# A change to a kernel

A Trainium2 kernel in raw Bass. Each change is traced through the code before it is run; then its result is given, and at the end why.

## The inputs

From the reference program:

~~~python
D_MODEL = 1024
BATCH = 1
SEQ = 1024
DEPTH = 2
CHUNK = 64
N_MIXERS = 2
EPS = 1e-6
RET_HEADS = 4
RET_QK_DIM = D_MODEL // RET_HEADS
RET_V_DIM = 2 * D_MODEL // RET_HEADS
RET_QK_WIDTH = RET_HEADS * RET_QK_DIM
RET_WIDTH = RET_HEADS * RET_V_DIM
ROPE_BASE = 10000.0
ATT_HEADS = 16
ATT_HEAD_DIM = 2 * D_MODEL // ATT_HEADS
ATT_WIDTH = ATT_HEADS * ATT_HEAD_DIM
LEFT_CHUNKS = 8
BAND = (LEFT_CHUNKS + 1) * CHUNK
MAX_REL = 2 * CHUNK
N_RET_LAYERS = (DEPTH + 1) // 2
N_ATT_LAYERS = DEPTH // 2
DEPTH_2 = 1
POOL_WINDOWS = (2, 4, 8, 16)
POOL_WIDTH = D_MODEL // 2
POOL_GROUP = POOL_WIDTH // len(POOL_WINDOWS)
N_HEADS = 8
QK_NOPE = 64
QK_ROPE = 32
QK_HEAD = QK_NOPE + QK_ROPE
V_HEAD = 64
ATTN_WIDTH = N_HEADS * V_HEAD
Q_LORA = D_MODEL // 4
KV_LORA = D_MODEL // 8
MIX_WIDTH = POOL_WIDTH + ATTN_WIDTH
IN_SPLITS = (POOL_WIDTH, POOL_WIDTH, Q_LORA, KV_LORA, QK_ROPE, ATTN_WIDTH)
IN_WIDTH = sum(IN_SPLITS)
ROPE_THETA = 10000.0
Q_BLOCK = 128
def setup_inputs(seed=0):
    out = dict(first_inputs(seed))
    for name, value in second_inputs(seed + 1).items():
        if name != "x":
            out[name + "_2"] = value
    return out
def setup_inputs(seed=0):
    import zlib
    import numpy as np
    out = dict(_drawn_inputs(seed))
    spreads = {}
    factors = {'att_q_g': 8.0,
     'att_k_g': 8.0,
     'att_rel_bias': 2.772,
     'ada_b_2': 6.256,
     'norm_g_2': 6.959,
     'pool_scale_2': 8.0,
     'g_q_lat_2': 8.0,
     'w_uq_2': 5.587,
     'g_kv_lat_2': 8.0,
     'g_qnorm_2': 8.0,
     'g_knorm_2': 8.0}
    for name, (base, spread) in spreads.items():
        noise = np.random.default_rng([zlib.crc32(name.encode()), seed]).standard_normal(out[name].shape)
        drawn = base * np.exp(spread * noise) if base else spread * noise
        out[name] = __import__('jax').numpy.asarray(drawn.astype(out[name].dtype))
    for name, factor in factors.items():
        out[name] = (out[name] * factor).astype(out[name].dtype)
    return out
~~~

## The kernel

This version passes the check below. Parts that the changes do not touch are left out, as marked.

~~~python
from contextlib import ExitStack
import math
import numpy as np
import concourse.bass as bass
from concourse import mybir
F32 = mybir.dt.float32
F32R = mybir.dt.float32r
I32 = mybir.dt.int32
ALU = mybir.AluOpType
ACT = mybir.ActivationFunctionType
AX = mybir.AxisListType
P = 128
D = 1024
S = 1024
# ... lines 15 to 26 left out
LEFT = 4
# ... lines 28 to 30 left out
LH, LQK, LNOPE, LROPE, LV = 8, 96, 64, 32, 64
# ... lines 32 to 36 left out
TWO_PI = 2.0 * math.pi
C1 = 6.28125
C2 = round((TWO_PI - C1) * 2**20) / 2**20
# ... lines 40 to 46 stand in the diff
for _h in range(4):
    BLOCKS[RQK[_h]] = (32 * _h + 8, "F", None, 256)
    BLOCKS[RV[_h]] = (32 * _h, "T", None, 256)
    BLOCKS[RG[_h]] = (32 * _h + 16, "F", "silu", 256)
    BLOCKS[AV[_h]] = (ATT0 + 40 * _h, "T", None, 256)
    BLOCKS[AQ[_h]] = (ATT0 + 40 * _h + 8, "T", "unit", 256)
    BLOCKS[AK[_h]] = (ATT0 + 40 * _h + 16, "T", "unit", 256)
# ... lines 54 to 58 left out
SILU = [s for s in range(32) if BLOCKS[s][2] == "silu"]
UNIT = [s for s in range(32) if BLOCKS[s][2] == "unit"]
QUADS = ("c11", "c21", "c22", "c12")
# ... lines 62 to 78 stand in the diff
        for c in range(4):
            out[l, c] = len(slots)
            slots += [("O", l, c, k) for k in range(PAIRS[l] // 2)]
    return slots, product, out, up
WSLOTS, PRODUCT, OUT, UP = _ring()
VARIANTS = ("a11", "a12", "a22", "s2", "s3", "s1", "s4")
V_AT = {"a11": 0, "a12": 16, "s3": 32, "s4": 48, "s2": 64, "s1": 80, "a22": 96}
# ... lines 86 to 91 stand in the diff
ADA_BLOCKS = (*range(1, 10), *range(13, 18))
O_EARLY = (4, 5, 4)
L_FIRST = 4
LAST = 2
def raw_load(j, s):
    l = 2 if s >= 28 else 1 if s >= 12 else 0
    return 1 + s + 8 * l
# ... lines 99 to 104 left out
def build_program(nc, t):
    with ExitStack() as ctx:
        def sb(name, shape, dt=F32):
            return ctx.enter_context(nc.sbuf_tensor(name, shape, dt))
# ... lines 109 to 116 left out
        eps = sb("eps", [P, 1])
        ccol = sb("ccol", [P, 5, KD])
        st = sb("st", [P, 192])
        gains = sb("gains", [P, 16])
        qk_rows = sb("qk_rows", [P, 2, LROPE])
        cos2 = sb("cos2", [P, NT, HR])
        sin2 = sb("sin2", [P, NT, HR])
        cols = sb("cols", [P, 3, 2, KD])
        norm_col = sb("norm_col", [P, 3, KD])
# ... lines 126 to 132 stand in the diff
        def place(name, at, shape, dt=F32):
            size = 4 * int(np.prod(shape[1:]))
            assert at * 1024 + size <= ARENA * 1024, (name, at, size)
            with ExitStack() as own:
                if at:
                    own.enter_context(nc.sbuf_tensor(f"below_{name}", [P, int(at * 256)], F32))
                return own.enter_context(nc.sbuf_tensor(name, shape, dt))
        x_hi = {v: place(f"{v}_hi", V_AT[v], [P, 4, 512], F32R) for v in VARIANTS}
        x_lo = {v: place(f"{v}_lo", V_AT[v] + 8, [P, 4, 512], F32R) for v in VARIANTS}
        x_raw = {v: place(f"{v}_raw", at, [P, 4, 512]) for v, at in (
# ... lines 143 to 148 stand in the diff
        raw_second = [place(f"raw_second{i}", at, [P, 1024]) for i, at in enumerate((124, 120))]
        m1_second = [place(f"m1_second{l}", at, [P, 1024]) for l, at in enumerate((186, 186, 196))]
        x_in = place("x_in", 164, [P, 4, D])
        xn = place("xn", 180, [P, 4, D])
        x_first = place("x_first", 64, [P, 4, D])
        ada_first = [place(f"ada_first{n}", at, [P, ADA, 512]) for n, at in enumerate((0, 18, 36, 80))]
        acc_first = place("acc_first", 100, [P, 4, 512])
        ang = place("ang", 186, [P, S])
        turns = place("turns", 190, [P, S])
# ... lines 158 to 164 stand in the diff
        sin = place("sin", 200, [P, S])
        r_q = [place(f"r_q{n}", at, [P, 2, S]) for n, at in enumerate((164, 96))]
        r_k = [place(f"r_k{n}", at, [P, 2, S]) for n, at in enumerate((172, 104))]
# ... lines 168 to 223 left out
        ld = [sem(f"raw_in{j}") for j in range(5)]
        second_in = [sem(f"second_in{i}") for i in range(2)]
        w_rounded, w_split, w_used = sem("w_rounded"), sem("w_split"), sem("w_used")
        sums_done = sem("sums_done")
        m1s_done = sem("m1s_done")
        ev = sem("ev")
        p_silu, p_unit = sem("p_silu"), sem("p_unit")
        u_sums, u_roots = sem("u_sums"), sem("u_roots")
        chain = sem("chain")
        stored = {c: sem(f"stored_{c}") for c in QUADS}
# ... lines 234 to 241 left out
        m_in, m_acc, m_red, m_row, m_st = (
# ... lines 243 to 267 left out
        (l_sums, l_roots, l_latok, l_diff, l_ydone, l_yready, l_lturned, l_lhi, l_llo, l_rcopied,
         l_updone, l_upfree, l_sq, l_rr, l_kchain, l_sdone, l_max, l_neg, l_exp, l_rinv, l_prob,
         l_vhi, l_vfree, l_phi, l_half_ok, l_hturned, l_headhi, l_hlow, l_pdone, l_pevac, l_odone, l_added, l_gated) = (
            sem(n) for n in ("l_sums", "l_roots", "l_latok", "l_diff", "l_ydone", "l_yready",
                             "l_lturned", "l_lhi", "l_llo", "l_rcopied", "l_updone", "l_upfree", "l_sq", "l_rr",
# ... lines 273 to 279 stand in the diff
            return 2 * l + a
        def turn_place(a, k):
            return (k + 4) % 8 if a else k
        TURNED_ACT, TURNED_DVE = ((0, 2, 4, 6), (4, 5, 6, 7, 0, 2, 3)), ((1, 3, 5, 7), (1,))
        def turned_evac(engine, l, a, k):
            if k in TURNED_ACT[a]:
                engine.wait_ge(n_act, 11 * l + 4 * a + TURNED_ACT[a].index(k) + 1)
            else:
                engine.wait_ge(n_dve, 5 * l + 4 * a + TURNED_DVE[a].index(k) + 1)
# ... lines 289 to 301 left out
        def set_of(s, i):
            if s in FIRST_BLOCK[0:3]:
                return (0, 0, 2, 3, 0, 3, 2)[i]
            if s - 1 in FIRST_BLOCK[0:3]:
# ... lines 306 to 314 stand in the diff
            nw = BLOCKS[s][3]
            return banks.rearrange("p b (h n) -> p b h n", h=2)[:, :, :, 0:nw]
# ... lines 317 to 334 stand in the diff
                if i < 2 and s - 1 in FIRST_BLOCK[0:3]:
                    return second_quad(s, i)[:, 2 * j:2 * j + 2]
                return raw_quad(SOURCE[i], s)[:, 2 * j:2 * j + 2]
            if kind[0] == "U":
                if kind[1] < 2:
                    return up_part(raw[R11][:, :], kind[1])
                j, e = (R11, R12, R22)[kind[1] // 2], kind[1] % 2
            else:
                _, l, c, k = kind
# ... lines 344 to 348 left out
        def w_ring(ring, n):
            kind = WSLOTS[n]
# ... lines 351 to 358 left out
            if kind[0] == "P":
                nw = BLOCKS[kind[1]][3]
# ... lines 361 to 414 left out
        QUERY_BANK = (2, 6, 0, 2, 6, 0, 2, 6)
        VALUE_BANK = (4, 5, 7, 4, 5, 7, 6, 7)
# ... lines 417 to 445 left out
        def _(sp):
            def load_raw(j, s):
                k0, nw = (4 if j in (R21, R22) else 0), BLOCKS[s][3]
                c0 = nw if j in (R12, R22) else 0
                w0 = BLOCKS[s][0] + k0
                sp.dma_start(raw_quad(j, s), t["w"][w0:w0 + 4, :, c0:c0 + nw].rearrange("k p n -> p k n"))\
                    .then_inc(ld[j], 16)
            def load_second(l, i):
# ... lines 454 to 456 left out
                nw, w0 = BLOCKS[s][3], BLOCKS[s][0] + 4 * i
                sp.dma_start(second_quad(s, i), t["w"][w0:w0 + 4, :, 0:nw].rearrange("k p n -> p k n"))\
                    .then_inc(second_in[i], 16)
            def load_pair(l, p):
                j, _ = raw_pair(l, p)
                w0 = out_rows(l, p)
                sp.dma_start((raw_mix if l == 2 else raw)[j][:, :].rearrange("p (k n) -> p k n", k=2),
                             t["w"][w0:w0 + 2].rearrange("k p n -> p k n")).then_inc(ld[j], 16)
            def load_up(p):
                j, w0 = (R11, R12, R22)[p], MIX0 + 32 + (4, 0, 2)[p]
                sp.dma_start(raw[j][:, :].rearrange("p (k n) -> p k n", k=2),
                             t["w"][w0:w0 + 2].rearrange("k p n -> p k n")).then_inc(ld[j], 16)
            def next_pair(l, p):
                sp.wait_ge(w_split, OUT[l, 0] + 2 * (p - 4) + 2)
                load_pair(l, p)
            def store(s, quad):
                n = SILU.index(s) if s in SILU else UNIT.index(s) if s in UNIT else None
                kind = BLOCKS[s][2]
# ... lines 475 to 497 stand in the diff
                sp.wait_ge(n_turned, 16 if n < 9 else 32)
                sp.dma_start(ada_c[:, :, :], t["ada"][4 + n]).then_inc(m_in, 16)
            def ada_store(n):
                sp.wait_ge(m_row, n + 1)
                sp.dma_start(t["mod"][4 + n:5 + n], m_rowbuf[0:1, :]).then_inc(m_st, 16)
            def x_load(l, a, b):
                src = t["x"] if l == 0 else t["res"]
                m = 4 * a + b
                sp.dma_start(x_in[:, b], src[m * P:(m + 1) * P, :]).then_inc(x_got[b], 16)
            def x_save(l, a, b):
                m = 4 * a + b
# ... lines 509 to 518 stand in the diff
                        elif l < 2:
                            load_pair(l, p)
                        elif p < 3:
# ... lines 522 to 528 stand in the diff
                    if last and after:
# ... lines 530 to 550 stand in the diff
                        after(5)
                    store(s, "c22")
                    store(s, "c12")
                if after:
                    after(6)
            def gate_load(l):
                sp.wait_ge(m_st, 16 * (6 * l + 2))
                sp.dma_start(gate[:, :], t["mod"][6 * l + 4:6 * l + 6, :].rearrange("a n -> (a n)")
                             .partition_broadcast(P)).then_inc(gate_in, 16)
            def col_load(l):
                sp.wait_ge(m_st, 16 * (6 * l + 2))
# ... lines 562 to 866 left out
        def _(pe):
            def product(out, a_hi_, a_lo_, b_hi_, b_lo_, first, last):
                pe.matmul(out, a_hi_, b_hi_, start=first, stop=False, skip_group_check=True)
                pe.matmul(out, a_hi_, b_lo_, start=False, stop=False, skip_group_check=True)
                return pe.matmul(out, a_lo_, b_hi_, start=False, stop=last, skip_group_check=True)
# ... lines 872 to 883 left out
            def bank_wait(s, i):
                if s in FIRST_BLOCK[0:3]:
                    if i < 4 and s > 0:
                        pe.wait_ge(ev, evicted(s - 1, "c12"))
                    if i == 0 and s > 0:
                        pe.wait_ge(o_free, 16 * FIRST_BLOCK.index(s) - 4)
                    if i == 1:
                        pe.wait_ge(m1s_done, s + 1)
                    if i > 3:
                        pe.wait_ge(ev, evicted(s, ("c11", "u2", "c21")[i - 4]))
                    return
                if s - 1 in FIRST_BLOCK[0:3]:
                    if i == 1:
                        pe.wait_ge(m1s_done, s + 1)
                    elif i in (3, 4, 5):
                        pe.wait_ge(ev, evicted(s - 1, {3: "v", 4: "u3", 5: "c12"}[i]))
                    elif i in (2, 6):
                        pe.wait_ge(ev, evicted(s, {2: "c11", 6: "u2"}[i]))
                    return
                if s - 2 in FIRST_BLOCK[0:3] and i < 4:
                    pe.wait_ge(ev, evicted(s - 1, ("u3", "c21", "v", "c12")[i]))
# ... lines 905 to 911 stand in the diff
                if i == 4:
# ... lines 913 to 919 stand in the diff
                added = i == 1 and s - 1 in FIRST_BLOCK[0:3]
                bank_wait(s, i)
                for j in range(2):
                    n = PRODUCT[s, i] + j
                    pe.wait_ge(w_split, n + 1)
                    if s == FIRST_BLOCK[l]:
                        pe.wait_ge(x_split, split_count(l, v, j))
                    hi, lo = w_ring(w_hi, n), w_ring(w_lo, n)
                    for e in range(2):
# ... lines 929 to 933 left out
                        if (s, i, k) == (11, 6, 2):
                            pe.wait_ge(ev, evicted(11, "c21"))
# ... lines 936 to 939 left out
                        for b in range(2 if kind == "F" else 4):
                            cut = slice(b * P, (b + 1) * P)
                            if kind == "F":
                                mm = product(out[:, b], hi[:, e, cut], lo[:, e, cut], x_hi[v][:, k], x_lo[v][:, k],
                                             k == 0 and not added, k == 3)
                            else:
                                mm = product(out[:, b // 2, b % 2], x_hi[v][:, k, cut], x_lo[v][:, k, cut],
# ... lines 947 to 1340 left out
        def _(act):
            act_links = [0]
            def act_link(ins):
                act_links[0] += 1
                ins.then_inc(act_chain, 1)
# ... lines 1346 to 1352 stand in the diff
                            act.wait_ge(second_in[i], 16 * (FIRST_BLOCK.index(s - 1) + 1))
                    elif j == 0 and i in (0, 1, 6):
                        act.wait_ge(ld[SOURCE[i]], 16 * raw_load(SOURCE[i], s))
                    elif j == 0:
                        act.wait_ge(sums_done, 4 * s + {2: 4, 3: 3, 4: 2, 5: 1}[i])
                elif kind[0] == "U":
                    if kind[1] % 2 == 0:
                        act.wait_ge(ld[(R11, R12, R22)[kind[1] // 2]], 16 * 49)
                else:
                    _, l, q, k = kind
                    slot = q * (PAIRS[l] // 2) + k
                    if slot % 2 == 0:
                        j, count = raw_pair(l, slot // 2)
                        act.wait_ge(ld[j], 16 * count)
                if kind[0] == "U" and kind[1] in (2, 3):
                    act.wait_ge(w_split, product_end(31, 2))
                elif kind[0] == "U":
                    act.wait_ge(w_used, n - RING + 1 - (2 if kind[1] > 3 else 0))
                elif n >= RING:
                    act.wait_ge(w_used, n - RING + 1)
                act.activation(w_ring(w_hi, n), w_source(n), ACT.Copy).then_inc(w_rounded, 1)
            def stats(l, a, b):
                e = 8 * l + 4 * a + b
                src = x_first if l == 0 and a else x_in
# ... lines 1377 to 1384 left out
                act.activation(n_st[:, 1, l, 4 * a + b:4 * a + b + 1], n_st[:, 0, l, 4 * a + b:4 * a + b + 1], ACT.Sqrt,
                               scale=1.0 / D, bias=eps[:, 0:1]).then_inc(n_root, 1)
            def turned(l, a, k):
                act.wait_ge(cols_ready, l + 1)
                act.wait_ge(n_turned, 8 * half_of(l, a) + turn_place(a, k) + 1)
                dst = x_raw[("a11", "a12", "a21", "a22")[2 * a + k // 4]]
                act.activation(dst[:, k % 4], ps[:, 4 + k % 4], ACT.Identity, scale=cols[:, l, 1, k:k + 1],
                               bias=cols[:, l, 0, k:k + 1]).then_inc(n_act, 1)
# ... lines 1393 to 1405 left out
            def o_round_pair(l, a, kp):
                if l == 0:
# ... lines 1408 to 1412 left out
                    for c in range(2):
                        at = 2 * kp + c
                        ins = act.activation(o_hi[0][a][:, at // 4, at % 4], o_raw[0][a][:, at // 4, at % 4], ACT.Identity,
                                             scale=gn_col[:, at:at + 1])
                    ins.then_inc(o_round, 1)
# ... lines 1418 to 1426 left out
                        act.wait_ge(l_gated, 2 * (4 * kp - 5) + a + 1)
                act.activation(o_pair(o_hi[l], l, a, kp), o_pair(o_raw[l], l, a, kp), ACT.Copy).then_inc(o_round, 1)
# ... lines 1429 to 1448 stand in the diff
                    for b in range(3):
                        stats(l, 1, b)
                hi(PRODUCT[s + 1, 0])
                if l:
                    stats(l, 1, 3)
                hi(PRODUCT[s + 1, 0] + 1)
# ... lines 1455 to 1475 left out
                product_slots(s + 1, SECOND_ORDER[2])
            def projections(l, meanwhile=None):
# ... lines 1478 to 1484 stand in the diff
                            elif i > 1:
                                product_slots(s, SECOND_ORDER[i + 1])
                        elif s + 1 < end:
                            product_slots(s + 1, 0)
                        elif l == 2:
# ... lines 1490 to 1498 stand in the diff
                        if i == 6:
                            post(s, "c21")
                        if meanwhile:
                            meanwhile(s, i)
                        if i == 6 and s in ADA_BLOCKS:
                            n = ADA_BLOCKS.index(s)
                            act.wait_ge(m_red, n + 1)
                            if n:
                                act.wait_ge(m_st, 16 * n)
# ... lines 1508 to 1789 left out
        def _(dve):
            links = [0]
            def link(ins):
                links[0] += 1
                ins.then_inc(chain, 1)
                dve.wait_ge(chain, links[0])
            def normalized(l, a, b):
                e = 8 * l + 4 * a + b
                r = n_st[:, 1, l, 4 * a + b:4 * a + b + 1]
                src = x_first if l == 0 and a else x_in
                dve.wait_ge(n_root, e + 1)
                link(dve.reciprocal(r, r))
                dst = x_first if l == 0 and a else xn
                dve.tensor_scalar(dst[:, b], src[:, b], r, None, ALU.mult).then_inc(n_xn, 1)
            def turned(l, a, k):
                dve.wait_ge(n_turned, 8 * half_of(l, a) + turn_place(a, k) + 1)
                dst = x_raw[("a11", "a12", "a21", "a22")[2 * a + k // 4]]
# ... lines 1807 to 1813 left out
            def operand_sum(l, v, c):
                left, op, right = {"s1": ("a21", ALU.add, "a22"), "s2": ("s1", ALU.subtract, "a11"),
# ... lines 1816 to 1822 left out
                dve.tensor_tensor(x_raw[v][:, sl], x_raw[left][:, sl], x_raw[right][:, sl], op).then_inc(x_sums, 1)
            def weight_sum(s, n):
                dst, left, right = WEIGHT_SUMS[n]
                dve.wait_ge(sums_done, 4 * s + n)
                if n == 0:
                    dve.wait_ge(ld[R11], 16 * raw_load(R11, s))
                    dve.wait_ge(ld[R12], 16 * raw_load(R12, s))
                    if s:
                        dve.wait_ge(w_split, product_end(s - 1, 5))
                if n == 1:
                    dve.wait_ge(ld[R22], 16 * raw_load(R22, s))
                if n == 2:
                    dve.wait_ge(w_split, product_end(s, 0))
                if n == 3:
                    if s - 1 in FIRST_BLOCK[0:3]:
                        dve.wait_ge(ld[R21], 16 * raw_load(R21, s))
# ... lines 1839 to 1844 stand in the diff
                    "c21": (2, m1s, u3, None), "c22": (5, u3, u3, None), "v": (5, u2, u2, None),
                    "c12": (6, u2, u2, None)}[what]
                dve.wait_ge(w_used, product_end(s, i))
                if what == "u2" and s in FIRST_BLOCK[0:3]:
                    dve.wait_ge(w_split, product_end(s + 1, 1))
                if what == "u2":
                    base = m1_home(s)
                if free:
                    dve.wait_ge(stored[free], 16 * s)
                if what in ("c11", "u2"):
                    dve.wait_ge(m1s_done, s + 1)
                dve.wait_ge(ev, evicted(s, what) - 1)
                if what == "c11" and s - 1 in FIRST_BLOCK[0:3]:
                    dve.tensor_copy(quad_tile(c11, s), product_banks(s, 1)).then_inc(ev, 1)
                    return
# ... lines 1860 to 1876 stand in the diff
                c = ccol[:, 3 if which == 2 else 0]
                if third == 0:
# ... lines 1879 to 1881 left out
                for k in ((0, 1, 2), (3, 4, 5), (6, 7))[third]:
                    other = ada_c[:, KD] if k == 0 else acc[:, :]
                    ins = dve.scalar_tensor_tensor(acc[:, :], ada_c[:, k], c[:, k:k + 1], other, ALU.mult, ALU.add)
                    if k < KD - 1:
                        link(ins)
                    else:
                        ins.then_inc(m_acc, 1)
            def first_block(l):
# ... lines 1890 to 1918 left out
                evict(s, "c22")
                evict(s, "v")
            def projections(l, meanwhile=None):
# ... lines 1922 to 1936 stand in the diff
                    evict(s, "c11")
# ... lines 1938 to 1968 stand in the diff
                n = 16 * l + 4 * q + b
                cut = slice(512 * c, 512 * c + 512)
                if b == 3:
                    dve.wait_ge(w_used, out_end(l, q))
# ... lines 1973 to 1978 left out
                dve.tensor_tensor(o_tmp[:, n % 2], ps[:, 4 * (q % 2) + b], gate[:, cut], ALU.mult).then_inc(o_free, 1)
# ... lines 1980 to 1982 left out
                dve.tensor_tensor(x_in[:, b, cut], x_in[:, b, cut], o_tmp[:, n % 2], ALU.add).then_inc(o_x, 1)
            def o_split_pair(l, a, kp):
                dve.wait_ge(o_round, o_split_count(l, a, kp))
                if l == 0:
                    for c in range(2):
                        at = 2 * kp + c
                        ins = dve.scalar_tensor_tensor(
# ... lines 1990 to 2457 left out
    bias = np.concatenate([ab.reshape(18, 1, 1, 512), np.zeros((18, P - 1, 1, 512), np.float32)], 1)
# ... lines 2459 to 2491 left out
def kernel(**inputs):
# ... lines 2493 to 2499 left out
    t["res"] = nc.dram_tensor("res", (S, D), F32, kind="Internal").ap()
# ... lines 2501 to 2506 left out
~~~

## The check

Each version is built for the chip and then run in the instruction-level simulator with its race detector on. The run must end, and the outputs must be finite and agree with the reference within bounds. A version can fail by a data race, a semaphore race, a deadlock, NaN or inf, wrong values, a read of memory that it has not written, or a refusal by the build. The simulator fills memory that was never written with NaN and refuses most reads of bytes that still belong to an earlier tile.

## Change 1, to the kernel above

~~~diff
--- before.py
+++ after.py
@@ -40,7 +40,7 @@
 C3 = TWO_PI - C1 - C2
 MAGIC = 1.5 * 2**23
 RQK, RV, RG = (0, 2, 4, 5), (1, 3, 6, 7), (8, 9, 10, 11)
-AV, AQ, AK, AG = (12, 17, 26, 27), (18, 20, 22, 24), (19, 21, 23, 25), (13, 14, 15, 16)
+AV, AQ, AK, AG = (12, 17, 18, 27), (19, 21, 23, 25), (20, 22, 24, 26), (13, 14, 15, 16)
 LU, LAT, LGP, LGA = 28, 29, 30, 31
 FIRST_BLOCK = (0, 12, 28, 32)
 BLOCKS = {}
@@ -62,17 +62,26 @@
 RING = 4
 PAIRS = (32, 32, 16)
 SECOND_ORDER = (0, 1, 4, 3, 2, 5, 6)
+WIDE = AQ
+WIDE_ORDER = (0, 3, 1, 4, 5, 2, 6)
+def wide_of(s):
+    return s if s in WIDE else s - 1 if s - 1 in WIDE else None
 def product_order(l):
     first = FIRST_BLOCK[l]
     second = [(first + 1, i) for i in SECOND_ORDER]
     start = [(first, 0), second[0], (first, 1), second[1]] + [(first, i) for i in range(2, 7)] + second[2:]
-    return start + [(s, i) for s in range(first + 2, FIRST_BLOCK[l + 1]) for i in range(7)]
+    rest = [s for s in range(first + 2, FIRST_BLOCK[l + 1]) if s - 1 not in WIDE]
+    return start + [(s, i) for s in rest for i in (WIDE_ORDER if s in WIDE else range(7))]
 def _ring():
     slots, product, out, up = [], {}, {}, []
     for l in range(3):
         for s, i in product_order(l):
             product[s, i] = len(slots)
-            slots += [("P", s, i, j) for j in range(2)]
+            if s in WIDE:
+                product[s + 1, i] = len(slots)
+                slots += [("W", s, i, k) for k in range(4)]
+            else:
+                slots += [("P", s, i, j) for j in range(2)]
         if l == 2:
             up = [len(slots) + n for n in range(6)]
             slots += [("U", n) for n in range(6)]
@@ -86,6 +95,7 @@
 SUM_ORDER = (("s1", 0), ("s2", 0), ("s1", 1), ("s4", 0), ("s2", 1), ("s3", 0), ("s4", 1), ("s3", 1))
 R11, R12, R21, R22, RX = range(5)
 SOURCE = (R11, R21, R21, R11, R12, RX, R22)
+WIDE_SUMS = (0, 2, 1, 3)
 WEIGHT_SUMS = ((RX, R12, R11), (R12, R22, R12), (R11, R22, RX), (R21, R21, R11))
 A_PIECES = ((0, 0), (1, 0), (0, 1), (1, 1))
 ORDER = (0, 4, 1, 5, 2, 6, 3, 7)
@@ -126,7 +136,7 @@
         gn_col = sb("gn_col", [P, 16])
         n_st = sb("n_st", [P, 2, 3, NT])
         r_st = sb("r_st", [P, 2, RH * NT])
-        u_st = sb("u_st", [P, 2, 4, 8])
+        u_st = (sb("u_st", [P, 2, 4, 8]), r_st[:, :, :].rearrange("p a (q m) -> p a q m", q=4))
         ps = ctx.enter_context(nc.psum_tensor("ps", [P, 8, 512], F32))
         psf = ps[:, :, :].rearrange("p b n -> p (b n)")
         ARENA = 204
@@ -143,6 +153,10 @@
             ("a11", 32), ("a12", 56), ("a21", 40), ("a22", 80), ("s1", 88), ("s2", 48), ("s3", 40), ("s4", 56))}
         m1s, c11, u2, u3 = (place(n, 112 + 4 * k, [P, 1024]) for k, n in enumerate(("m1s", "c11", "u2", "u3")))
         quads = {"c11": c11, "c21": m1s, "c22": u3, "c12": u2}
+        m1s_k, c11_k, u2_k, u3_k = (place(n, at, [P, 1024]) for n, at in (
+            ("m1s_k", 176), ("c11_k", 152), ("u2_k", 180), ("u3_k", 156)))
+        quads_k = {"c11": c11_k, "c21": m1s_k, "c22": u3_k, "c12": u2_k}
+        raw_wide = [place(f"raw_wide{j}", at, [P, 4, 512]) for j, at in enumerate((184, 192, 144, 168, 160))]
         w_hi = place("w_hi", 128, [P, RING, 512], F32R)
         w_lo = place("w_lo", 136, [P, RING, 512], F32R)
         raw = [place(f"raw{j}", 144 + 4 * j, [P, 1024]) for j in range(5)]
@@ -158,7 +172,7 @@
         ada_c = place("ada_c", 164, [P, ADA, 512])
         acc = place("acc", 182, [P, 512])
         m_rowbuf = place("m_rowbuf", 184, [P, 512])
-        u_sq = place("u_sq", 196, [P, 1024])
+        u_sq = place("u_sq", 200, [P, 1024])
         gate = place("gate", 196, [P, D])
         o_tmp = place("o_tmp", 200, [P, 2, 512])
         cos = place("cos", 196, [P, S])
@@ -273,7 +287,7 @@
                              "l_kchain", "l_sdone", "l_max", "l_neg", "l_exp", "l_rinv",
                              "l_prob", "l_vhi", "l_vfree", "l_phi", "l_half_ok", "l_hturned", "l_headhi", "l_hlow", "l_pdone", "l_pevac", "l_odone", "l_added", "l_gated"))
         def product_end(s, i):
-            return PRODUCT[s, i] + 2
+            return PRODUCT[s, i] + (2 if wide_of(s) is None else 4)
         def out_end(l, c):
             return OUT[l, c] + PAIRS[l] // 2
         def half_of(l, a):
@@ -306,9 +320,24 @@
                 return (1, 1, 1, 3, 0, 2, 3)[i]
             return (2 * (s % 2) + (0, 1, 2, 3, 0, 1, 0)[i]) % 4
         EV = {"c11": 1, "u2": 2, "u3": 3, "c21": 4, "c22": 5, "v": 6, "c12": 7}
+        EV_WIDE = {"u2": 1, "c11": 3, "u3": 5, "c22": 7, "c21": 9, "c12": 12}
         def evicted(s, what):
-            return 7 * s + EV[what]
+            w = wide_of(s)
+            if w is None:
+                return 7 * s + EV[what]
+            return 7 * w + EV_WIDE[what] + (0 if s == w else 2 if what == "c12" else 1)
+        def unit_count(s, quad):
+            w = wide_of(s)
+            return 8 * WIDE.index(w) + 2 * ("c11", "c22", "c21", "c12").index(quad) + (s - w) + 1
+        def quad_buf(s, quad):
+            return quads_k[quad] if s - 1 in WIDE else quads[quad]
+        def wide_bank(s, i):
+            return 4 * ((WIDE_ORDER.index(i) + WIDE.index(s) + 1) % 2)
         def product_banks(s, i):
+            w = wide_of(s)
+            if w is not None:
+                b = wide_bank(w, i)
+                return ps[:, b:b + 4, 256 * (s - w):256 * (s - w) + 256]
             banks = ps[:, 2 * set_of(s, i):2 * set_of(s, i) + 2, :]
             if BLOCKS[s][1] == "F":
                 return banks
@@ -317,18 +346,25 @@
         def quad_tile(buf, s):
             if BLOCKS[s][1] == "F":
                 return buf[:, :].rearrange("p (b n) -> p b n", b=2)
+            if wide_of(s) is not None:
+                return buf[:, :].rearrange("p (b n) -> p b n", b=4)
             nw = BLOCKS[s][3]
             return buf[:, 0:4 * nw].rearrange("p (b h n) -> p b h n", b=2, h=2)
         def raw_quad(j, s):
+            w = wide_of(s)
+            if w is not None:
+                return raw_wide[j][:, :, 256 * (s - w):256 * (s - w) + 256]
             return raw[j][:, 0:4 * BLOCKS[s][3]].rearrange("p (k n) -> p k n", k=4)
         def second_quad(s, i):
             return raw_second[i][:, 0:4 * BLOCKS[s][3]].rearrange("p (k n) -> p k n", k=4)
         def m1_home(s):
-            return m1_second[FIRST_BLOCK.index(s - 1)] if s - 1 in FIRST_BLOCK[0:3] else m1s
+            return m1_second[FIRST_BLOCK.index(s - 1)] if s - 1 in FIRST_BLOCK[0:3] else quad_buf(s, "c21")
         def ada_bank(s):
             return 2 * set_of(s, 4 if s - 1 in FIRST_BLOCK[0:3] else 3)
         def w_source(n):
             kind = WSLOTS[n]
+            if kind[0] == "W":
+                return raw_wide[SOURCE[kind[2]]][:, kind[3]]
             if kind[0] == "P":
                 _, s, i, j = kind
                 nw = BLOCKS[s][3]
@@ -475,23 +511,23 @@
                 if kind == "silu":
                     sp.wait_ge(p_silu, 4 * n + QUADS.index(quad) + 1)
                 elif kind == "unit":
-                    sp.wait_ge(p_unit, 4 * n + QUADS.index(quad) + 1)
+                    sp.wait_ge(p_unit, unit_count(s, quad))
                 else:
                     sp.wait_ge(ev, evicted(s, quad))
                 a, c = int(quad[1]) - 1, int(quad[2]) - 1
-                buf = quad_tile(quads[quad], s)
+                buf = quad_tile(quad_buf(s, quad), s)
                 if BLOCKS[s][1] == "F":
                     rows, columns = slice(256 * c, 256 * c + 256), slice(512 * a, 512 * a + 512)
                     src = buf
                 else:
                     nw = BLOCKS[s][3]
                     rows, columns = slice(512 * a, 512 * a + 512), slice(nw * c, nw * c + nw)
-                    src = quads[quad][:, 0:4 * nw].rearrange("p (b n) -> p b n", b=4)
+                    src = quad_buf(s, quad)[:, 0:4 * nw].rearrange("p (b n) -> p b n", b=4)
                 sp.dma_start(rows_of(s)[rows, columns].rearrange("(b p) n -> p b n", p=P), src)\
                     .then_inc(stored[quad], 16)
             def in_memory(s):
                 for quad in QUADS:
-                    sp.wait_ge(stored[quad], 16 * (s + 1))
+                    sp.wait_ge(stored[quad], 16 * (s + (2 if s in WIDE else 1)))
             def ada_load(n):
                 if n:
                     sp.wait_ge(m_acc, n)
@@ -509,10 +545,51 @@
                 sp.wait_ge(o_x, 16 * l + 8 * a + 4 + b + 1)
                 sp.dma_start((t["res"] if l < LAST else t["out"])[m * P:(m + 1) * P, :], x_in[:, b])\
                     .then_inc(x_saved[b], 16)
+            def wide_store(s, quad):
+                for e in range(2):
+                    store(s + e, quad)
+            def wide_load(j, s):
+                for e in range(2):
+                    load_raw(j, s + e)
+            def wide_block(s, early):
+                following = s + 2 in WIDE
+                if s - 1 in UNIT:
+                    wide_store(s - 2, "c21")
+                sp.wait_ge(w_split, product_end(s, 3))
+                if following:
+                    wide_load(R11, s + 2)
+                if s - 1 in UNIT:
+                    wide_store(s - 2, "c12")
+                sp.wait_ge(w_split, product_end(s, 4))
+                if following:
+                    wide_load(R12, s + 2)
+                wide_store(s, "c11")
+                sp.wait_ge(w_split, product_end(s, 2))
+                if following:
+                    wide_load(R21, s + 2)
+                else:
+                    load_raw(R11, s + 2)
+                    load_raw(R12, s + 2)
+                    sp.wait_ge(stored["c11"], 16 * (s + 2))
+                    load_raw(R21, s + 2)
+                wide_store(s, "c22")
+                sp.wait_ge(w_split, product_end(s, 6))
+                if following:
+                    wide_load(R22, s + 2)
+                    return
+                early[s + 2]()
+                sp.wait_ge(stored["c22"], 16 * (s + 2))
+                load_raw(R22, s + 2)
+                wide_store(s, "c21")
+                wide_store(s, "c12")
             def projections(l, early=None, after=None):
                 first, end = FIRST_BLOCK[l], FIRST_BLOCK[l + 1]
                 for s in range(first, end):
                     last = s == end - 1
+                    if s in WIDE:
+                        wide_block(s, early)
+                    if wide_of(s) is not None:
+                        continue
                     def reload(j, p):
                         if not last:
                             load_raw(j, s + 1)
@@ -522,7 +599,7 @@
                             load_up(p)
                     if s - 1 in ADA_BLOCKS:
                         ada_store(ADA_BLOCKS.index(s - 1))
-                    if early and s in early:
+                    if early and s in early and s - 1 not in UNIT:
                         early[s]()
                     if s == 1:
                         late_loads()
@@ -530,21 +607,32 @@
                         after(0)
                         after(1)
                     sp.wait_ge(w_split, product_end(s, 2))
-                    reload(R21, 3)
+                    if s + 1 in WIDE:
+                        sp.wait_ge(m_st, 16 * 14)
+                        wide_load(R11, s + 1)
+                        wide_load(R12, s + 1)
+                        wide_load(R22, s + 1)
+                    else:
+                        reload(R21, 3)
                     store(s, "c11")
                     if last and after:
                         after(2)
                     sp.wait_ge(w_split, product_end(s, 3))
-                    reload(R11, 0)
+                    if s + 1 not in WIDE:
+                        reload(R11, 0)
                     if last and after:
                         after(3)
                     sp.wait_ge(w_split, product_end(s, 4))
-                    reload(R12, 1)
+                    if s + 1 in WIDE:
+                        wide_load(R21, s + 1)
+                    else:
+                        reload(R12, 1)
                     if last and after:
                         after(4)
                     store(s, "c21")
                     sp.wait_ge(w_split, product_end(s, 6))
-                    reload(R22, 2)
+                    if s + 1 not in WIDE:
+                        reload(R22, 2)
                     if s + 1 in ADA_BLOCKS:
                         ada_load(ADA_BLOCKS.index(s + 1))
                     if last and after:
@@ -905,7 +993,9 @@
                     if i == 0 and s - 1 in ADA_BLOCKS:
                         pe.wait_ge(m_row, ADA_BLOCKS.index(s - 1) + 1)
                     return
-                if i < 4:
+                if i < 4 and s - 1 in UNIT:
+                    pe.wait_ge(ev, evicted(s - 1, ("c21", "c21", "c12", "c12")[i]))
+                elif i < 4:
                     pe.wait_ge(ev, evicted(s - 1, ("c21", "u2", "c12", "v")[i]))
                 if i == 1 and s - 1 in ADA_BLOCKS:
                     pe.wait_ge(m_row, ADA_BLOCKS.index(s - 1) + 1)
@@ -913,7 +1003,28 @@
                     pe.wait_ge(m1s_done, s + 1)
                 if i > 4:
                     pe.wait_ge(ev, evicted(s, "c11" if i == 5 else "u3"))
+            def wide_product(s, i):
+                v, b0 = VARIANTS[i], wide_bank(s, i)
+                if i == 0:
+                    pe.wait_ge(ev, evicted(s - 1, "c21"))
+                elif i == 3:
+                    pe.wait_ge(ev, evicted(s - 1, "c12"))
+                elif i == 1:
+                    pe.wait_ge(m1s_done, s + 2)
+                else:
+                    pe.wait_ge(ev, evicted(s + 1, {4: "u2", 5: "c11", 2: "u3", 6: "c22"}[i]))
+                for k in range(4):
+                    n = PRODUCT[s, i] + k
+                    pe.wait_ge(w_split, n + 1)
+                    for b in range(4):
+                        cut = slice(b * P, (b + 1) * P)
+                        mm = product(ps[:, b0 + b], x_hi[v][:, k, cut], x_lo[v][:, k, cut], w_hi[:, n % RING],
+                                     w_lo[:, n % RING], k == 0 and i in (0, 3, 5), k == 3)
+                    mm.then_inc(w_used, 1)
             def block_product(l, s, i):
+                if s in WIDE:
+                    wide_product(s, i)
+                    return
                 v = VARIANTS[i]
                 kind, nw = BLOCKS[s][1], BLOCKS[s][3]
                 out = product_banks(s, i)
@@ -1346,7 +1457,13 @@
                 act.wait_ge(act_chain, act_links[0])
             def hi(n):
                 kind = WSLOTS[n]
-                if kind[0] == "P":
+                if kind[0] == "W":
+                    _, s, i, k = kind
+                    if k == 0 and i in (0, 1, 6):
+                        act.wait_ge(ld[SOURCE[i]], 16 * raw_load(SOURCE[i], s + 1))
+                    elif k == 0:
+                        act.wait_ge(sums_done, 4 * s + {2: 8, 3: 4, 4: 6, 5: 2}[i])
+                elif kind[0] == "P":
                     _, s, i, j = kind
                     if i < 2 and s - 1 in FIRST_BLOCK[0:3]:
                         if j == 0:
@@ -1429,20 +1546,35 @@
             def m1s_copy(s):
                 act.wait_ge(w_used, product_end(s, 0))
                 if s - 1 not in FIRST_BLOCK[0:3]:
-                    act.wait_ge(stored["c21"], 16 * s)
+                    act.wait_ge(stored["c21"], 16 * (s if wide_of(s) is None else wide_of(s)))
                 act.activation(quad_tile(m1_home(s), s), product_banks(s, 0), ACT.Copy).then_inc(m1s_done, 1)
             def post(s, quad):
                 if s in SILU:
                     act.wait_ge(ev, evicted(s, quad))
                     act.activation(quads[quad][:, :], quads[quad][:, :], ACT.Silu).then_inc(p_silu, 1)
                 elif s in UNIT:
-                    q = QUADS.index(quad)
-                    act.wait_ge(u_sums, 4 * UNIT.index(s) + q + 1)
-                    act.activation(u_st[:, 1, q], u_st[:, 0, q], ACT.Sqrt, scale=1.0 / P, bias=eps[:, 0:1])\
+                    q, e = QUADS.index(quad), s - wide_of(s)
+                    act.wait_ge(u_sums, unit_count(s, quad))
+                    act.activation(u_st[e][:, 1, q], u_st[e][:, 0, q], ACT.Sqrt, scale=1.0 / P, bias=eps[:, 0:1])\
                         .then_inc(u_roots, 1)
             def product_slots(s, i):
-                for j in range(2):
+                for j in range(2 if wide_of(s) is None else 4):
                     hi(PRODUCT[s, i] + j)
+            def wide_block(s):
+                for p, i in enumerate(WIDE_ORDER):
+                    if p == 1:
+                        for e in range(2):
+                            m1s_copy(s + e)
+                    ahead = PRODUCT[s, i] + RING
+                    hi(ahead)
+                    hi(ahead + 1)
+                    quad = {0: "c12", 3: "c11", 5: "c22", 6: "c21"}.get(p)
+                    if quad and (p or s - 1 in UNIT):
+                        for e in range(2):
+                            post(s + e if p else s + e - 2, quad)
+                    if p < 6 or s + 2 in WIDE:
+                        hi(ahead + 2)
+                        hi(ahead + 3)
             def first_block(l):
                 s = FIRST_BLOCK[l]
                 if l:
@@ -1478,7 +1610,9 @@
                 first_block(l)
                 first, end = FIRST_BLOCK[l] + 1, FIRST_BLOCK[l + 1]
                 for s in range(first, end):
-                    for i in range(7):
+                    if s in WIDE:
+                        wide_block(s)
+                    for i in range(7 if wide_of(s) is None else 0):
                         if i < 6:
                             if s > first:
                                 product_slots(s, i + 1)
@@ -1490,9 +1624,12 @@
                             hi(UP[0])
                         if i == 1 and s > first:
                             m1s_copy(s)
-                        if i == 0 and s > first:
+                        if i == 0 and s > first and s - 1 not in UNIT:
                             post(s - 1, "c22")
-                        if i == 1 and s > first:
+                        if i == 1 and s > first and s - 1 not in UNIT:
+                            post(s - 1, "c12")
+                        if i == 1 and s - 1 in UNIT:
+                            post(s - 2, "c12")
                             post(s - 1, "c12")
                         if i == 3:
                             post(s, "c11")
@@ -1839,6 +1976,73 @@
                     dve.wait_ge(w_split, product_end(s, 1))
                 dve.tensor_tensor(raw_quad(dst, s), raw_quad(left, s), raw_quad(right, s), ALU.subtract)\
                     .then_inc(sums_done, 1)
+            def wide_sum(s, n):
+                dst, left, right = WEIGHT_SUMS[n]
+                at = WIDE_SUMS.index(n)
+                dve.wait_ge(sums_done, 4 * s + 2 * at)
+                if n == 0:
+                    dve.wait_ge(ld[R11], 16 * raw_load(R11, s + 1))
+                    dve.wait_ge(ld[R12], 16 * raw_load(R12, s + 1))
+                    dve.wait_ge(w_split, product_end(s - 1, 5))
+                if n == 2:
+                    dve.wait_ge(ld[R22], 16 * raw_load(R22, s + 1))
+                    dve.wait_ge(w_split, product_end(s, 0))
+                if n == 3:
+                    dve.wait_ge(ld[R21], 16 * raw_load(R21, s + 1))
+                    dve.wait_ge(w_split, product_end(s, 1))
+                dve.tensor_tensor(raw_wide[dst][:, :, :], raw_wide[left][:, :, :], raw_wide[right][:, :, :],
+                                  ALU.subtract).then_inc(sums_done, 2)
+            def wide_evict(s, what):
+                i, quad, base, free = {
+                    "u2": (3, "c12", "c21", "c12"), "c11": (1, "c11", None, "c11"), "u3": (4, "c22", "c21", "c22"),
+                    "c22": (5, "c22", "c22", None), "c21": (2, "c21", "c21", None), "c12": (6, "c12", "c12", None)}[what]
+                dve.wait_ge(w_used, product_end(s, i))
+                if what == "u2":
+                    dve.wait_ge(m1s_done, s + 2)
+                if free:
+                    dve.wait_ge(stored[free], 16 * s)
+                for e in range(2):
+                    banks, out = product_banks(s + e, i), quad_tile(quad_buf(s + e, quad), s + e)
+                    if base is None:
+                        ins = dve.tensor_copy(out, banks)
+                    else:
+                        if base == quad and e == 0:
+                            dve.wait_ge(ev, evicted(s, what) - (2 if what == "c12" else 1))
+                        ins = dve.tensor_tensor(out, quad_tile(quad_buf(s + e, base), s + e), banks, ALU.add)
+                    ins.then_inc(ev, 2 if what == "c12" else 1)
+            def wide_block(s):
+                if s - 1 in UNIT:
+                    wide_evict(s - 2, "c12")
+                else:
+                    evict(s - 1, "c12")
+                    wide_sum(s, 0)
+                wide_sum(s, 2)
+                if s - 1 in UNIT:
+                    unit_sums(s - 2, "c12")
+                    unit_sums(s - 1, "c12")
+                    unit_scale(s - 2, "c12")
+                    unit_scale(s - 1, "c12")
+                wide_sum(s, 1)
+                wide_evict(s, "u2")
+                wide_sum(s, 3)
+                wide_evict(s, "c11")
+                for e in range(2):
+                    unit_sums(s + e, "c11")
+                for e in range(2):
+                    unit_scale(s + e, "c11")
+                wide_evict(s, "u3")
+                if s + 2 in WIDE:
+                    wide_sum(s + 2, 0)
+                wide_evict(s, "c22")
+                for e in range(2):
+                    unit_sums(s + e, "c22")
+                for e in range(2):
+                    unit_scale(s + e, "c22")
+                wide_evict(s, "c21")
+                for e in range(2):
+                    unit_sums(s + e, "c21")
+                for e in range(2):
+                    unit_scale(s + e, "c21")
             def evict(s, what):
                 i, buf, base, free = {
                     "c11": (1, c11, m1s, "c11"), "u2": (3, u2, m1s, "c12"), "u3": (4, u3, u2, "c22"),
@@ -1860,17 +2064,17 @@
                 dve.tensor_tensor(quad_tile(buf, s), quad_tile(base, s), product_banks(s, i), ALU.add)\
                     .then_inc(ev, 1)
             def unit_sums(s, quad):
-                q = QUADS.index(quad)
+                q, e, whole = QUADS.index(quad), s - wide_of(s), quad_buf(s, quad)
                 dve.wait_ge(ev, evicted(s, quad))
-                link(dve.tensor_tensor(u_sq[:, :], quads[quad][:, :], quads[quad][:, :], ALU.mult))
-                dve.tensor_reduce(u_st[:, 0, q], u_sq[:, :].rearrange("p (m n) -> p m n", m=8), AX.X, ALU.add)\
+                link(dve.tensor_tensor(u_sq[:, :], whole[:, :], whole[:, :], ALU.mult))
+                dve.tensor_reduce(u_st[e][:, 0, q], u_sq[:, :].rearrange("p (m n) -> p m n", m=8), AX.X, ALU.add)\
                     .then_inc(u_sums, 1)
             def unit_scale(s, quad):
-                q = QUADS.index(quad)
-                dve.wait_ge(u_roots, 4 * UNIT.index(s) + q + 1)
-                link(dve.reciprocal(u_st[:, 1, q], u_st[:, 1, q]))
-                whole = quads[quad][:, :].rearrange("p (m n) -> p m n", m=8)
-                dve.tensor_tensor(whole, whole, u_st[:, 1, q].unsqueeze(2).to_broadcast([P, 8, P]), ALU.mult)\
+                q, e = QUADS.index(quad), s - wide_of(s)
+                dve.wait_ge(u_roots, unit_count(s, quad))
+                link(dve.reciprocal(u_st[e][:, 1, q], u_st[e][:, 1, q]))
+                whole = quad_buf(s, quad)[:, :].rearrange("p (m n) -> p m n", m=8)
+                dve.tensor_tensor(whole, whole, u_st[e][:, 1, q].unsqueeze(2).to_broadcast([P, 8, P]), ALU.mult)\
                     .then_inc(p_unit, 1)
             def modulation(n, third):
                 which = (0, 0, 1, 1, 1, 1, 1, 1, 2, 2, 2, 2, 2, 2)[n]
@@ -1922,15 +2126,22 @@
                 first_block(l)
                 first, end = FIRST_BLOCK[l] + 1, FIRST_BLOCK[l + 1]
                 for s in range(first, end):
-                    before, unit = s - 1 in UNIT, s in UNIT
+                    if s in WIDE:
+                        wide_block(s)
+                    if wide_of(s) is not None:
+                        continue
+                    before = s - 1 in UNIT
                     piece = ADA_BLOCKS.index(s) if s in ADA_BLOCKS else None
-                    evict(s - 1, "c12")
+                    if before:
+                        wide_evict(s - 2, "c12")
+                    else:
+                        evict(s - 1, "c12")
                     for n in range(2 if s == first else 0, 4):
                         weight_sum(s, n)
                     if meanwhile:
                         meanwhile(s, 0)
                     if before:
-                        unit_scale(s - 1, "c22")
+                        unit_sums(s - 2, "c12")
                         unit_sums(s - 1, "c12")
                     if piece is not None:
                         modulation(piece, 0)
@@ -1938,31 +2149,23 @@
                     if meanwhile:
                         meanwhile(s, 1)
                     if before:
+                        unit_scale(s - 2, "c12")
                         unit_scale(s - 1, "c12")
-                    if unit:
-                        unit_sums(s, "c11")
                     if piece is not None:
                         modulation(piece, 1)
                     evict(s, "u2")
                     if meanwhile:
                         meanwhile(s, 2)
-                    if unit:
-                        unit_scale(s, "c11")
                     if piece is not None:
                         modulation(piece, 2)
                     evict(s, "u3")
                     evict(s, "c21")
-                    if unit:
-                        unit_sums(s, "c21")
                     if meanwhile:
                         meanwhile(s, 3)
                     evict(s, "c22")
                     evict(s, "v")
                     if meanwhile:
                         meanwhile(s, 4)
-                    if unit:
-                        unit_scale(s, "c21")
-                        unit_sums(s, "c22")
                 evict(end - 1, "c12")
             def output_tile(l, q, b):
                 a, c = divmod(q, 2)
~~~

### Trace

1. Hunks in order.
- Slot table: AQ becomes (19,21,23,25), AK (20,22,24,26), AV's third entry 18.
- Ring: new `WIDE`, `WIDE_ORDER = (0,3,1,4,5,2,6)`; a pair (s, s+1) shares seven products of four "W" slots. `WIDE_SUMS` is (0,2,1,3).
- `u_st` becomes a pair whose second part is `r_st` rearranged.
- New arena buffers: `m1s_k` 176, `c11_k` 152, `u2_k` 180, `u3_k` 156; `raw_wide` at 184, 192, 144, 168, 160. `u_sq` moves to 200.
- `product_end`, `evicted`, `unit_count`, `product_banks` and `quad_tile` gain pair forms.
- SP: `wide_store`, `wide_load`, `wide_block`, and a changed block 18.
- PE: `wide_product` on four banks at a time.
- ACT: `hi`, `post`, `m1s_copy`, `wide_block`.
- DVE: `wide_sum`, `wide_evict`, `wide_block`, and changed unit code.

2. Do the new names and shapes build? `r_st` is [P, 2, RH*NT]; with four heads and eight tiles that is 32, so `q=4` leaves m=8, the shape of `u_st`. `raw_wide` tiles are 4*512*4 = 8192 bytes. They cover 184-192, 192-200, 144-152, 168-176 and 160-168 KiB; `u_sq` covers 200-204. The arena ends at 204, so all fit. Each matmul writes `ps[:, b0 + b]`, one 512-column bank, within the one-bank limit. No refusal appears in the printed lines.

3. Are the `ev` counts consistent? For pair 19/20, 7*19 = 133. Evictions run u2 (134, 135), c11 (136, 137), u3 (138, 139), c22 (140, 141), c21 (142, 143), then c12 by 2 each (145, 147). `EV_WIDE` gives c12 at 133+12 = 145 and 133+14 = 147. The next block starts from 7*21 = 147. Consistent.

4. Is the PSUM accumulation right? For s=19, `wide_bank` gives i=0 bank 4, i=3 bank 0, i=1 bank 4, i=4 bank 0, i=5 bank 4, i=2 bank 0, i=6 bank 4. Start is set for i in (0, 3, 5). So banks 4-7 hold p0, then p0+p1, which is c11. Banks 0-3 hold p3, p3+p4, p3+p4+p2. Banks 4-7 then restart with p5, p5+p6.
The evictions give u2 = m1+p3, u3 = m1+p3+p4, c22 = u3+p5, c21 = m1+p3+p4+p2, c12 = u2+p5+p6. These match the old formulas. `first_mm` clears whole banks in the written quadrants, as the Trainium skill's page "PSUM — Partial Sum Buffer" states, and each bank has one open group at a time, so no bits are lost.

5. Does entry into banks wait rightly? Block 18 uses sets (0,1,2,3,0,1,0). Product (19,0) needs banks 4-7, sets 2 and 3, last read by u2 and c21 of block 18; it waits for `evicted(s - 1, "c21")`, the later one. Product (19,3) waits for c12 of 18, the last of all. Later ones wait u2, c11, u3 and c22 of block s+1. These close.

6. Could ACT, DVE, PE and SP stick on the way into pair 19? ACT at block 18, i=6 issues the four slots of (19,0); the last waits for the first to be used, which needs only c21 of 18 evicted. DVE then does c12 of 18, sum 0, sum 2. Sum 2 waits the split of product 0. ACT's slots of i=3 wait `sums_done` 4*19+4, the value after sums 0 and 2. The m1 copies come before the slots of i=1, and u2 follows. No cycle is met up to u2.

7. First wide loads. In block 18, SP loads R11, R12, R22 after the split of (18,2) and `m_st` 16*14, all fourteen modulation rows, so `ada_c`, `acc` and `m_rowbuf` are finished. R21 at 144-152 lies on the old raw0 and raw1, and is loaded after the split of (18,4); in the narrow order products 2 and 3 came before that, so sum 3 has read raw0. RX at 160 is guarded by `product_end(s - 1, 5)`. These first loads hold.

8. Now the reloads inside the pair: who still reads R11 when it is overwritten? SP in `wide_block(19)`: s-1 = 18 is not in UNIT, so the first action is `sp.wait_ge(w_split, product_end(s, 3))`, then, since 21 is in WIDE, `wide_load(R11, s + 2)`. That writes `raw_wide[0]`, 184-192 KiB, the same tile as pair 19 uses.
Readers of `raw_wide[0]` in pair 19: products 0 and 3 (SOURCE gives R11), sum 0, and sum 3, for `WEIGHT_SUMS[3]` is `(R21, R21, R11)`. Sum 3 subtracts the R11 that sum 2 made.

9. Is sum 3 before the split of product 3? With base slot N = PRODUCT[19,0], product 3 holds slots N+4..N+7, and product 1 holds N+8..N+11. SP's wait is met at `w_split` = N+8. Sum 3 has `dve.wait_ge(w_split, product_end(s, 1))`, met only at N+12. So sum 3 always starts after the condition that releases the DMA.
In the narrow order product 2, whose weights sum 3 makes, was split before product 3, and a wait on product 3 covered sum 3. `WIDE_ORDER` moves 3 ahead of 1 and 2, and that cover is gone.

10. Does anything else hold the load? `load_raw` as printed is a bare `dma_start` with `then_inc(ld[j], 16)`. The only wait in front is `product_end(s, 3)`. Sum 3 waits for `sums_done`, `ld[R21]` and `w_split`, none on `ld[R11]` of pair 21. So neither orders the DMA write against the DVE read. On DVE, sum 3 stands after `wide_evict(s, "u2")`, which needs product 3 fully used, so the DMA is normally in flight or landed by then. If it lands first, R21 minus the raw R11 of pair 21 enters product 2 and spoils c21.

11. The other reloads, briefly. R12 is read by sums 0 and 1 and product 4; it is reloaded after `product_end(s, 4)`, later than both. R21 goes after product 2, R22 after product 6. Only R11 is exposed, at pairs 19, 21 and 23. For s=25 the reload goes to raw[0] after product 2, which is late enough. The entries of `early` are left out, so key 27 cannot be confirmed; that call comes after the R11 fault anyway if it is only reached at run time.

12. Weighing. The unordered DMA write of R11 for pair 21 against sum 3 of pair 19 exists on every schedule and is met in layer 1's first pair. Wrong values in c21 would follow from it but are only seen at the outputs. The race detector should report the pair of accesses first. The forecast is a data race.

Verdict before the run: it fails with a data race (chance of passing: 4 in 100).

### Result

The version failed with a data race.

~~~text
RaceCondition: Single-core race (core 0)
READ(raw_wide0) without proper synchronization with prior op WRITE(raw_wide0) that updates raw_in0 to 480, but this READ only waited on raw_in0 >= 464. The prior op is SDMA packets on HWDGE queue of SP (qSPDynamicHW) engines 0,1,2,3,4,5,6,7,8,9,10,11,12,13,14,15 (#291 on engine 0).
Prior Instruction I-675 :  SP DMACopy wait:S[w_split]>=338 out=[dt.float32@raw_wide0_set:[[2048, 128], [512, 4], [1, 256]]] in=[dt.float32@in_w_set+11534336:[[512, 128], [65536, 4], [1, 256]]] queue=qSPDynamicHW mode=Copy oob_is_err=True cce_op=AluOpType.bypass single_packet=False ant_dge_precooked=True  update:S[raw_in0]+=16
Current Instruction I-25023 : DVE TensorTensor out=[dt.float32@raw_wide2_set:[[2048, 128], [1, 2048]]] in=[dt.float32@raw_wide2_set:[[2048, 128], [1, 2048]], dt.float32@raw_wide0_set:[[2048, 128], [1, 2048]]] op=AluOpType.subtract  update:S[sums_done]+=2
~~~

## Trying a fix

Steps 8 to 10 found it. The write is the pair-21 load released at `w_split` 338 and raising `raw_in0` to 480; the reader is sum 3 of pair 19, covered by 464 only. The load must wait for sum 3, `sums_done` 4*s+8, after the c12 store that `u2` needs.

~~~diff
--- before.py
+++ after.py
@@ -557,8 +557,9 @@
                     wide_store(s - 2, "c21")
                 sp.wait_ge(w_split, product_end(s, 3))
-                if following:
-                    wide_load(R11, s + 2)
                 if s - 1 in UNIT:
                     wide_store(s - 2, "c12")
+                if following:
+                    sp.wait_ge(sums_done, 4 * s + 8)
+                    wide_load(R11, s + 2)
                 sp.wait_ge(w_split, product_end(s, 4))
                 if following:
~~~

Sum 3 lifts `sums_done` to 4*s+8, so the load follows its read; the wait on product 3 stays. The c12 store goes first because `u2`, ahead of sum 3 on DVE, waits for it, so no cycle arises. The next sum 0 comes later and waits for this load. The remaining risk is a second fault that the race hid, in the left-out entries of `early` or among the reused buffers. Chance of passing: 74 in 100.

The patched version failed with a data race.

~~~text
RaceCondition: Single-core race (core 0)
WRITE(u_sq) without proper synchronization with prior op READ(u_sq) which is DVE instruction #718, but this WRITE is only synchronized with DVE instructions through #717.
Prior Instruction I-25034 : DVE TensorReduce wait:S[chain]>=182 out=[dt.float32@u_st_set:[[64, 128], [1, 8]]] in=[dt.float32@u_sq_set:[[1024, 128], [128, 8], [1, 128]]] op=AluOpType.add axis=AxisListType.X  update:S[u_sums]++1
Current Instruction I-25036 : DVE TensorTensor wait:S[ev]>=137 out=[dt.float32@u_sq_set:[[1024, 128], [1, 1024]]] in=[dt.float32@c11_k_set:[[1024, 128], [1, 1024]], dt.float32@c11_k_set:[[1024, 128], [1, 1024]]] op=AluOpType.mult  update:S[chain]++1
~~~

### A second try, on top of the first

The first fault is gone; another that it hid now shows. The message names DVE #718, the reduction reading `u_sq`, and the next square writing it, synchronized only through #717. The square waits for `ev` 137: 7*19 + 3 + 1 is c11 of block 20, so both belong to pair 19. `link` covers block 19's square; the reduction raises `u_sums`, which DVE never awaits. The old code had other work and waits between two `unit_sums`; the change's loops `for e in range(2)` call them back to back. The square needs all earlier reductions complete. `unit_count` follows the DVE order c11, c22, c21, c12, two each, so `unit_count(s, quad) - 1` counts exactly these. Placing the wait in `unit_sums` mends c22, c21 and c12 too, including the calls in block 27.

~~~diff
--- before.py
+++ after.py
@@ -2068,4 +2068,5 @@
                 q, e, whole = QUADS.index(quad), s - wide_of(s), quad_buf(s, quad)
                 dve.wait_ge(ev, evicted(s, quad))
+                dve.wait_ge(u_sums, unit_count(s, quad) - 1)
                 link(dve.tensor_tensor(u_sq[:, :], whole[:, :], whole[:, :], ALU.mult))
                 dve.tensor_reduce(u_st[e][:, 0, q], u_sq[:, :].rearrange("p (m n) -> p m n", m=8), AX.X, ALU.add)\
~~~

The wait asks only for reductions already issued on DVE, so it cannot deadlock, and the first one asks for 0. It orders every square after the previous read of `u_sq`. In-place scaling is covered by `link`, sums by `sums_done`, and the evictions that update in place by `ev`. A third fault may remain around block 27, where left-out `early` work or loads could meet `u_sq` at 200 or the second buffers. Chance of passing: 72 in 100.

The patched version passed the check.

The check found no third fault behind the two, also around block 27. It does not show which part of the first patch was needed, and the patched version was not run on a chip. Both reported pairs are now ordered, so the patch cures them. It gives up some overlap: the R11 load for pairs 21, 23 and 25 may no longer start before sum 3 ends. The kept wait on product 3 becomes redundant there. R12, R21 and R22 need no such move.

## Why change 1 failed

A reload may be released only by a condition that follows every compute engine's read of its tile. Blocks 19 to 26 once ran products 0 to 6 in order: product 2's weights came from sum 3 and were split before product 3's, so the wait on product 3 covered the read. `WIDE_ORDER` took that cover away.

The second rule is the check's: program order on one engine does not order a write of `u_sq` after the previous read, so a wait must. Before the change a `unit_scale` stood between any two `unit_sums`. Its wait for `u_roots`, which ACT raises after waiting for `u_sums`, covered the reduction.

The first fault could do harm on a chip. The Trainium skill's big-picture page says that engines run in parallel, meet only through semaphores, and that unsynchronised access is a real hazard. Sum 3 could subtract the next pair's R11. Harm from the `u_sq` pair on a chip is not shown.

The trace in hindsight. The forecast was right, by the true cause. Steps 8 to 10 decided it: N+8 releases the load while sum 3 needs N+12. With N=330 these are 338 and 342, and the message prints 338.

No step looked at the adjacent `unit_sums` calls, so the race on `u_sq` was missed; the first fault hid it until the second run.

Step 6 is false in "the last waits for the first to be used". Slot N+3 waits for `w_used` at n-RING+1 = N, so for block 18's last slot, 329. Its corollary "needs only c21 of 18 evicted" falls too. Neither touches the verdict.

Step 2's 32 rests on `RH`, whose value is left out. Step 11 leaves `early` open and supposes that the call may be reached only at run time. `early[s + 2]()` is a Python call made while the program is built, and this version was built and ran as far as the race, so key 27 exists. The message shows pair 19; the same exposure at pairs 21 and 23 follows from the code.

To carry over. When a change reorders products that share a staging buffer, recheck each reload wait against every reader of that buffer, in-place sums included, since the old order may have been what made the wait sufficient. Recheck scratch tiles in the same way when calls become adjacent.
